# A change to a kernel

A Trainium2 kernel in raw Bass. Each change is traced through the code before it is run; then its result is given, and at the end why.

## The inputs

From the reference program:

~~~python
D_MODEL = 1024
BATCH = 1
SEQ = 256
DEPTH = 1
N_MOD = 6
EPS = 1e-6
GM_CHUNK = 128
GM_HEAD = 128
GM_GROUPS = D_MODEL // GM_HEAD
GM_WIDTH = GM_GROUPS * GM_HEAD
SSM_INNER = 2 * D_MODEL
SSM_HEAD_DIM = 64
SSM_HEADS = SSM_INNER // SSM_HEAD_DIM
SSM_GROUPS = 8
SSM_STATE = 128
SSM_CONV = 4
SSM_CHUNK = 128
CONV_DIM = SSM_INNER + 2 * SSM_GROUPS * SSM_STATE
D_FF = 4 * D_MODEL
IN_SIZES = (GM_WIDTH, GM_WIDTH, SSM_INNER, CONV_DIM, SSM_HEADS, D_MODEL, D_MODEL)
IN_WIDTH = sum(IN_SIZES)
MOBA_HEAD_DIM = 64
MOBA_HEADS = (D_MODEL // 2) // MOBA_HEAD_DIM
MOBA_WIDTH = MOBA_HEADS * MOBA_HEAD_DIM
MOBA_BLOCK = 256
MOBA_TOPK = 3
Q_BLOCK = 128
GLA_HEADS = 4
GLA_VAL_DIM = (D_MODEL // 2) // GLA_HEADS
GLA_KEY_DIM = GLA_VAL_DIM // 2
GLA_VWIDTH = GLA_HEADS * GLA_VAL_DIM
GLA_KWIDTH = GLA_HEADS * GLA_KEY_DIM
GLA_GATE_RANK = 16
GLA_GATE_TAU = 16.0
GLA_CHUNK = 64
MIX_WIDTH = MOBA_WIDTH + GLA_VWIDTH
D_FF_2 = 256 * ((8 * D_MODEL // 3 + 255) // 256)
CONV_WIDTH = 3
def setup_inputs(seed=0):
    out = dict(first_inputs(seed))
    for name, value in second_inputs(seed + 1).items():
        if name != "x":
            out[name + "_2"] = value
    return out
def setup_inputs(seed=0):
    import zlib
    import numpy as np
    out = dict(_drawn_inputs(seed))
    spreads = {}
    factors = {'gm_norm_w': 8.0,
     'gm_bs': 3.605,
     'conv_b': 8.0,
     'd_skip': 5.008,
     'ssm_norm_w': 4.883,
     'attn_norm_g_2': 3.033,
     'b_gate_2': 2.853,
     'gla_norm_g_2': 6.55,
     'ffn_norm_g_2': 3.97,
     'conv_b_2': 4.075,
     'final_norm_g_2': 2.848}
    for name, (base, spread) in spreads.items():
        noise = np.random.default_rng([zlib.crc32(name.encode()), seed]).standard_normal(out[name].shape)
        drawn = base * np.exp(spread * noise) if base else spread * noise
        out[name] = jnp.asarray(drawn.astype(out[name].dtype))
    for name, factor in factors.items():
        out[name] = (out[name] * factor).astype(out[name].dtype)
    return out
~~~

## The kernel

This version passes the check below. Parts that the changes do not touch are left out, as marked.

~~~python
from contextlib import ExitStack, contextmanager
import concourse.bass as bass
from concourse import mybir
ALU = mybir.AluOpType
ACT = mybir.ActivationFunctionType
AX_X = mybir.AxisListType.X
F32 = mybir.dt.float32
F32R = mybir.dt.float32r
U32 = mybir.dt.uint32
P = 128
T = 256
TT = T // P
D = 1024
KT = D // P
EPS = 1e-6
NT = 4
SLOTS = 4
GROUPS_SGU = 8
HEADS = 32
SSD_GROUPS = 8
# ... lines 21 to 36 left out
GROUP, _g = {}, 0
for _name, _c, _n in STAGES:
    GROUP[_name] = _g
    _g += _c * _n
MOD_FIRST = 4
# ... lines 42 to 45 left out
EVAC_XBC, EVAC_ZG, EVAC_FF1, EVAC_IN2, EVAC_UP = 4, 12, 20, 28, 34
# ... lines 47 to 49 left out
def landed_group(g):
    if g < GROUP["zg"]:
        return RAW_FIRST + g
    if g < GROUP["gm"]:
        return RAW_FIRST + GROUP["zg"] + 2 * (g - GROUP["zg"])
    return RAW_FIRST + 8 + g
class Steps:
# ... lines 57 to 63 left out
    def loop(self, trips, per):
        start = self.n
        with self.eng.Fori(0, trips) as i:
            self.base, self.n = i * per + start, 0
            yield i
            assert self.n == per, self.n
        self.base, self.n = 0, start + trips * per
def spread(ap, axis, n):
    ap = ap.unsqueeze(axis)
    shape = list(ap.shape)
    shape[axis] = n
    return ap.broadcast_to(shape)
def two_blocks(nc, panels, x_t, cols_d, square_d, ws_t, bs_rows, wdt_d, wglr_d, wgu_d, rope_d, levels_d, neg_d, out):
    with ExitStack() as ctx:
        def at(name, kb, shape, dt=F32):
            return nc.alloc_sbuf_tensor_at(name, [P] + shape, dt, offset=16896 + int(kb * 1024))
        def sem(name):
            return ctx.enter_context(nc.semaphore(name))
# ... lines 82 to 86 left out
        act_hi = at("act_hi", 56, [KT, T], F32R)
        act_lo = at("act_lo", 64, [KT, T], F32R)
        xbc = at("xbc", 72, [32, T])
        zg = at("zg", 104, [32, T])
# ... lines 91 to 103 stand in the diff
        c_in = at("c_in", 172, [HPG, P])
        state = at("state", 174, [T])
        xw = at("xw", 175, [T])
        b_tok = at("b_tok", 201, [P])
        cbm = at("cbm", 201.5, [2, P])
        tmp_a = at("tmp_a", 160, [KT, T])
        tmp_b = at("tmp_b", 168, [KT, T])
# ... lines 111 to 140 left out
        ones = at("ones", 180.25, [P])
        avg_d = at("avg_d", 180.75, [P])
        avg_g = at("avg_g", 181.25, [P])
# ... lines 144 to 146 left out
        eps = at("eps", 182.625, [1])
        zero8 = at("zero8", 182.6875, [8])
        wst = at("wst", 183, [GROUPS_SGU, P])
        bs_sb = at("bs_sb", 187, [GROUPS_SGU, P])
# ... lines 151 to 160 left out
        dts = at("dts", 194.5, [8, TT, HEADS])
# ... lines 162 to 166 left out
        small = at("small", 204.5, [96])
# ... lines 168 to 170 left out
        upto, after, ident, turn = (square[:, i, :] for i in range(4))
        proj_ps = ctx.enter_context(nc.psum_tensor("proj_ps", [P, 2, NT * T], F32))
        aux = ctx.enter_context(nc.psum_tensor("aux", [P, 4, 512], F32))
# ... lines 174 to 176 left out
        taken = sem("taken")
        used = sem("used")
        evac_act = sem("evac_act")
        evac_dve = sem("evac_dve")
        names = {
            "SP or GpSimd or ACT loads": "cols_in x_in early_in sgu_in late_in",
            "an engine's own steps": "act_step dve_step pool_step",
            "memsets and first conversions": "ready padded c_ready wdt_hi_ok wdt_ok ws_masked exp_a_ok",
            "modulation": "spare_used mod_mm mod_done",
            "RMS norms": "sq_done ms_mm rt_done rs_done nrm_t nrm_hi nrm_lo sqw_done rs_mm ratio_ok res_ok",
            "SGU": "v_ss v_rt v_ready sgu_mm sgu_y sgu_hi sgu_done",
            "dt": "dt_mm dt_abs dt_exp dt_u dt_ln dt_ok wend_mm wend_ok",
# ... lines 189 to 195 stand in the diff
                   "og_mm og_ok og_sq og_ms og_rt gla_f gla_h gla_ok",
            "MoBA": "turn_mm turn_read rope_ok sc_mm max_ok exp_ok p_ok pt_mm pt_ok ym_mm ym_h ym_ok",
            "second MLP": "fpadded fc_pool fc_done fc_silu glu_f glu_h glu_ok",
            "result": "fin_ok stored",
            "a register's wait was carried (read by nobody)": "settled",
        }
        S = {n: sem(n) for line in names.values() for n in line.split()}
        def col(name, k=0, n=1):
            return cols[:, COL[name] + k:COL[name] + k + n]
        def col_at(name, k):
            return cols[:, bass.ds(k + COL[name], 1)]
# ... lines 207 to 229 left out
        def settle(eng):
            eng.sem_inc(S["settled"], 1)
        def flat(ap):
            return ap.rearrange("p a b -> p (a b)")
        @block.gpsimd
        def _(pool):
            step = Steps(pool, S["pool_step"])
# ... lines 237 to 251 left out
            def chunk_taps(c, name, taps):
                for at_col, where, width in ((0, name + "_w", NT * taps), (16, name + "_b", NT)):
                    src = cols[:, bass.ds(c * width + COL[where], width)] if not isinstance(c, int) else col(where, c * width, width)
                    settle(pool)
                    last = nc.gpsimd.tensor_copy(taps_sb[:, at_col:at_col + width], src)
# ... lines 257 to 272 left out
            def ssd_side(g, par):
                pool.wait_ge(S["y_ok"], g + 1)
# ... lines 275 to 277 left out
                nc.gpsimd.tensor_copy(stg[:, par, 3:4], xbc[:, bass.ds(g + 24, 1), :]).then_inc(S["stg_ok"], 1)
                for c in range(2):
# ... lines 280 to 283 left out
                    nc.gpsimd.tensor_tensor(out=a_upto[:, c], in0=spread(dts[:, 1, c, bass.ds(g * HPG, HPG)], 2, P),
                                            in1=spread(upto, 1, HPG), op=ALU.mult).then_inc(S["upto_ok"], 1)
                pool.wait_ge(S["xdt_ok"], g + 1)
                settle(pool)
                nc.gpsimd.tensor_tensor(out=xw[:].rearrange("p (h d) -> p h d", h=HPG),
                                        in0=xdt[:, 0].rearrange("p (h d) -> p h d", h=HPG),
                                        in1=spread(dts[:, 2, 0, bass.ds(g * HPG, HPG)], 2, 64),
                                        op=ALU.mult).then_inc(S["xw_ok"], 1)
                pool.wait_ge(S["ecum_ok"], g + 2)
                nc.gpsimd.tensor_tensor(out=c_in[:], in0=c_in[:], in1=spread(stg[:, par, 3, P:T], 1, HPG),
                                        op=ALU.mult).then_inc(S["cin_ok"], 1)
# ... lines 295 to 305 stand in the diff
                halves = lambda ap: ap.rearrange("p (n m) -> p n m", m=2 * m)
                pool.wait_ge(S["lev_e"], e + 1)
                if e >= 2:
# ... lines 309 to 313 left out
            def fconv_chunk(c, par):
                pool.wait_ge(evac_act, EVAC_UP + c + 1)
# ... lines 316 to 326 left out
        def _(act):
            def split_hi(g, s, rg=None):
                rg = landed_group(g) if rg is None else rg
                act.wait_ge(landed[s], rg * 16 + 16)
                need(act, used, g * SLOTS + (s + 1 - SLOTS))
                nc.scalar.copy(w_hi[:, s, :], raw[:, s, :]).then_inc(hi_done, 1)
            def split_all(g, rg=None):
                for s in range(SLOTS):
                    split_hi(g, s, rg)
            def evac(dst, g, par, func=ACT.Copy):
                act.wait_ge(used, g * SLOTS + SLOTS)
                if not isinstance(g, int):
                    settle(act)
                src = proj_ps[:, par].rearrange("p (n t) -> p n t", n=dst.shape[1])
                if func == ACT.Copy:
                    return nc.scalar.copy(dst, src).then_inc(evac_act, 1)
                return nc.scalar.activation(dst, src, func).then_inc(evac_act, 1)
# ... lines 344 to 355 left out
            def norm_hi(a, shift, beside):
                for k in range(KT):
                    act.wait_ge(S["nrm_t"], KT * a + k + 1)
                    nc.scalar.activation(act_hi[:, k], tmp_a[:, k], ACT.Identity, bias=shift(k)).then_inc(S["nrm_hi"], 1)
# ... lines 360 to 363 left out
            nc.scalar.activation(silu_c[:], col("c", 0, 8), ACT.Silu).then_inc(S["c_ready"], 1)
            nc.scalar.activation(exp_a[:], col("a_log", 0, HEADS), ACT.Exp).then_inc(S["exp_a_ok"], 1)
# ... lines 366 to 371 left out
            nc.scalar.copy(wdt_hi[:], wdt[:]).then_inc(S["wdt_hi_ok"], 1)
            norm_hi(0, lambda k: modc[:, k:k + 1], lambda k: split_hi(0, k // 2) if k % 2 else None)
            for j in range(2):
                split_all(GROUP["v"] + j + 1)
                evac(v_sb[:, :, 512 * j:512 * j + 512], GROUP["v"] + j, j, ACT.Gelu_apprx_tanh)
            act.wait_ge(evac_act, 2)
            for t in range(TT):
                nc.scalar.activation(flat(tmp_b[:, 4 * t:4 * t + 4]), v_sb[:, t], ACT.Square,
# ... lines 380 to 392 stand in the diff
                dst = xbc[:, 4 * c:4 * c + 4] if fixed else xbc[:, bass.ds(c * NT, NT), :]
                settle(act)
                nc.scalar.activation(dst, conv_acc[:, par], ACT.Silu).then_inc(S["xbc_done"], 1)
            def conv_step(c, par, silu=True):
                for s in range(SLOTS):
# ... lines 398 to 403 stand in the diff
            conv_step(1, 1, silu=False)
            with act.Fori(0, 3) as i:
# ... lines 406 to 457 stand in the diff
                act.wait_ge(S["mix_f"], j + 1)
                nc.scalar.copy(act_hi[:, 4 * j:4 * j + 4], zg[:, 16 + 4 * j:20 + 4 * j]).then_inc(S["mix_h"], 1)
            split_all(GROUP["out"] + 1)
# ... lines 461 to 560 left out
            def gate_silu(c, par):
                act.wait_ge(S["fc_done"], c * NT + (NT + NT))
                nc.scalar.activation(fconv_acc[:, par, 0:2], fconv_acc[:, par, 0:2], ACT.Silu).then_inc(S["fc_silu"], 1)
# ... lines 564 to 595 left out
        def _(dve):
            step = Steps(dve, S["dve_step"])
            tt, ts, stt = nc.vector.tensor_tensor, nc.vector.tensor_scalar, nc.vector.scalar_tensor_tensor
            def split_lo(g, s):
                dve.wait_ge(hi_done, g * SLOTS + (s + 1))
                tt(out=w_lo[:, s, :], in0=raw[:, s, :], in1=w_hi[:, s, :].bitcast(F32), op=ALU.subtract).then_inc(taken, 1)
            def split_all(g):
                for s in range(SLOTS):
                    split_lo(g, s)
# ... lines 605 to 615 left out
            def mod_raw_panel(rg, par, s):
                dve.wait_ge(landed[s], rg * 16 + 16)
                mod_panel(raw[:, s], par, s, taken, rg * SLOTS + (s + 1))
            def mod_evac(m):
                dve.wait_ge(S["mod_mm"], m + 1)
                tt(out=modc[:, bass.ds(m * 4, 4)], in0=aux[:, 3, 0:4], in1=cols[:, bass.ds(m * 4 + COL["b_mod"], 4)],
                   op=ALU.add).then_inc(S["mod_done"], 1)
# ... lines 623 to 629 left out
            def norm_apply(a, scale, shift, beside):
                for k in range(KT + 2):
# ... lines 632 to 634 left out
                    if k >= 2:
                        dve.wait_ge(S["nrm_hi"], KT * a + k - 1)
                        stt(out=act_lo[:, k - 2], in0=tmp_a[:, k - 2], scalar=shift(k - 2), in1=act_hi[:, k - 2].bitcast(F32),
                            op0=ALU.add, op1=ALU.subtract).then_inc(S["nrm_lo"], 1)
# ... lines 639 to 646 left out
            def add_residual(j, par, gate=None):
                for nt in range(NT):
                    k = 4 * j + nt
                    src = proj_ps[:, par, nt * T:nt * T + T]
                    if gate is None:
                        last = tt(out=xres[:, k], in0=xres[:, k], in1=src, op=ALU.add)
                    else:
                        last = stt(out=xres[:, k], in0=src, scalar=modc[:, gate + k:gate + k + 1], in1=xres[:, k],
                                   op0=ALU.mult, op1=ALU.add)
                    last.then_inc(S["res_ok"], 1)
            nc.vector.memset(ones[:], 1.0).then_inc(S["ready"], 1)
            nc.vector.memset(avg_d[:], 1.0 / D).then_inc(S["ready"], 1)
            nc.vector.memset(avg_g[:], 1.0 / 256).then_inc(S["ready"], 1)
            nc.vector.memset(avg_v[:], 1.0 / P).then_inc(S["ready"], 1)
# ... lines 661 to 667 stand in the diff
            for s in range(SLOTS):
                mod_raw_panel(0, 0, s)
            for m in range(MOD_SPARE):
                if m == 1:
                    dve.wait_ge(S["mod_mm"], 1)
# ... lines 673 to 678 left out
            dve.wait_ge(S["mod_mm"], 2)
            for s in range(SLOTS):
                mod_raw_panel(1, 1, s)
            dve.wait_ge(S["mod_mm"], MOD_FIRST)
            tt(out=modc[:, 0:16], in0=aux[:, 1, 0:16], in1=col("b_mod", 0, 16), op=ALU.add).then_inc(S["mod_done"], MOD_FIRST)
            dve.wait_ge(S["mod_done"], MOD_FIRST)
            step(ts(out=modc[:, 8:16], in0=modc[:, 8:16], scalar1=1.0, scalar2=None, op0=ALU.add))
            norm_apply(0, lambda k: modc[:, 8 + k:9 + k], lambda k: modc[:, k:k + 1],
# ... lines 687 to 713 stand in the diff
                w = c * (NT * 4) + nt * 4
                step(stt(out=acc, in0=src[:, 1:1 + T], scalar=col_at("conv_w", w + 1), in1=acc, op0=ALU.mult, op1=ALU.add))
                stt(out=acc, in0=src[:, 0:T], scalar=col_at("conv_w", w), in1=acc, op0=ALU.mult,
                    op1=ALU.add).then_inc(S["conv_done"], 1)
            def conv_step(c, par, first=False, last=False):
                for s in range(SLOTS):
                    if not last:
                        split_lo(c + (GROUP["xbc"] + 1), s)
# ... lines 722 to 749 stand in the diff
                   in1=spread(dts[:, 0, :, bass.ds(g * HPG, HPG)], 3, 64), op=ALU.mult).then_inc(S["xdt_ok"], 1)
# ... lines 751 to 806 stand in the diff
                tt(out=ga, in0=ga, in1=gb, op=ALU.add).then_inc(S["mix_f"], 1)
                dve.wait_ge(S["mix_h"], j + 1)
                dve.wait_ge(S["mix_f"], j + 1)
                tt(out=act_lo[:, 4 * j:4 * j + 4], in0=ga, in1=act_hi[:, 4 * j:4 * j + 4].bitcast(F32),
                   op=ALU.subtract).then_inc(S["mix_ok"], 1)
            for j in range(2):
                for s in range(SLOTS - j):
                    split_lo(GROUP["out"] + j + 1, s)
                dve.wait_ge(used, (GROUP["out"] + j + 1) * SLOTS)
# ... lines 816 to 820 left out
            def ff1_step(c, par):
                split_all(c + (GROUP["ff1"] + 1))
                dve.wait_ge(evac_act, c + (EVAC_FF1 + 1))
                tt(out=sq_sb[:, par], in0=relu_sb[:, par], in1=relu_sb[:, par], op=ALU.mult).then_inc(S["sq_ok"], 1)
                dve.wait_ge(S["ffhi_ok"], c + 1)
                tt(out=ff_lo[:, bass.ds(c * NT, NT), :], in0=sq_sb[:, par].rearrange("p (n t) -> p n t", n=NT),
                   in1=ff_hi[:, bass.ds(c * NT, NT), :].bitcast(F32), op=ALU.subtract).then_inc(S["ff_ok"], 1)
# ... lines 828 to 847 left out
            for k in range(KT):
                last = stt(out=xres[:, k], in0=xres[:, k], scalar=col("final_norm_w", k), in1=rs_ps, op0=ALU.mult, op1=ALU.mult)
# ... lines 850 to 1003 left out
        def _(pe):
            mm = nc.tensor.matmul
            def panel(g, s, par, x_hi, x_lo, k0=0, first=False, last=False, rg=None, ks=2, release=1):
                rg = landed_group(g) if rg is None else rg
                pe.wait_ge(taken, rg * SLOTS + (s + 1))
                for nt in range(NT):
                    dst = proj_ps[:, par, nt * T:nt * T + T]
                    for k in range(ks):
                        hi = w_hi[:, s, k * 512 + nt * P:k * 512 + nt * P + P]
                        lo = w_lo[:, s, k * 512 + nt * P:k * 512 + nt * P + P]
                        xh, xl = x_hi[:, k0 + k], x_lo[:, k0 + k]
                        mm(dst, hi, xh, start=first and k == 0 and nt % 2 == 0, stop=False, skip_group_check=True)
                        mm(dst, hi, xl, start=False, stop=False, skip_group_check=True)
                        ins = mm(dst, lo, xh, start=False, stop=last and k == ks - 1, skip_group_check=True)
                ins.then_inc(used, release)
            def chunk(g, par, rg=None, x_ready=None):
                for s in range(SLOTS):
                    if x_ready:
                        pe.wait_ge(x_ready[0], x_ready[1] + 2 * s + 2)
                    panel(g, s, par, act_hi, act_lo, 2 * s, s == 0, s == SLOTS - 1, rg)
            def token_panel(g, s, par):
                pe.wait_ge(taken, landed_group(g) * SLOTS + (s + 1))
                for t in range(TT):
                    dst = proj_ps[:, par, t * 512:t * 512 + 512]
                    for k in range(2):
# ... lines 1029 to 1032 left out
                        ins = mm(dst, xl, wh, start=False, stop=s == SLOTS - 1 and k == 1)
# ... lines 1034 to 1039 left out
            def mean_square(n, j, weighted=False):
                for k in range(4 * j, 4 * j + 4):
                    for w, (sq, done) in enumerate(((tmp_b, "sq_done"), (tmp_a, "sqw_done"))[:1 + weighted]):
                        pe.wait_ge(S[done], (0 if w else KT * n) + k + 1)
                        for t in range(TT):
                            ins = mm(aux[:, 2, w * TT + t:w * TT + t + 1], sq[:, k, t * P:t * P + P], avg_d[:, 0:1],
                                     start=k + w + t == 0, stop=k == KT - 1, skip_group_check=True)
                if j == 1:
                    ins.then_inc(S["ms_mm"], 1)
            def row_of(n):
                pe.wait_ge(S["rs_done"], n + 1)
                mm(aux[:, 3, 0:T], ones[:], flat(diag[:]), start=True, stop=True).then_inc(S["rs_mm"], 1)
            def mod_sum(dst, par):
                for nt in range(NT):
                    ins = mm(dst[:, nt:nt + 1], mod_acc[:, par, nt * P:nt * P + P], ones[:, 0:1], start=True, stop=True)
                ins.then_inc(S["mod_mm"], 1)
            pe.wait_ge(S["ready"], N_READY)
            pe.wait_ge(taken, SLOTS)
# ... lines 1058 to 1062 left out
            pe.wait_ge(S["spare_used"], 2 * SLOTS)
            mod_sum(aux[:, 1, 8:12], 0)
            row_of(0)
            pe.wait_ge(taken, 2 * SLOTS)
# ... lines 1067 to 1075 stand in the diff
                    xh, xl = (a[:, k, t * P:t * P + P] for a in (act_hi, act_lo))
                    dst = aux[:, 0, t * HEADS:t * HEADS + HEADS]
                    mm(dst, xh, wdt_hi[:, k], start=k == 0, stop=False)
# ... lines 1079 to 1092 stand in the diff
            for g in range(GROUPS_SGU):
                for c in range(TT):
                    ins = mm(aux[:, g // 2, (g % 2) * T + c * P:(g % 2) * T + c * P + P], v_sb[:, c, g * P:g * P + P],
# ... lines 1096 to 1106 stand in the diff
                for c in range(2):
                    for pair in range(2):
                        ins = nc.tensor.transpose(aux[:, 0, c * T + pair * P:c * T + pair * P + P], x[:, pair, c * P:c * P + P], ident)
                ins.then_inc(S["t_mm"], 1)
                pe.wait_ge(S["state_ok"], g + 1)
                nc.tensor.transpose(aux[:, 1, T:T + P], b[:, 0:P], ident)
                for c in range(2):
                    ins = mm(aux[:, 1, c * P:c * P + P], b[:, c * P:c * P + P], c_t[:, c * P:c * P + P], start=True, stop=True)
                ins.then_inc(S["cb_mm"], 1)
                for c in range(2):
                    pe.wait_ge(S["upto_ok"], g * 2 + (c + 1))
# ... lines 1118 to 1124 stand in the diff
                mm(aux[:, 0], ones[:], flat(a_upto[:, 1]), start=True, stop=True).then_inc(S["cum_mm"], 1)
                zg_panel(2)
# ... lines 1127 to 1132 stand in the diff
                for h in range(HPG):
                    mm(y(h, 0), xdt[:, 0, 64 * h:64 * h + 64], decay[:, 0, h], start=True, stop=True)
                zg_panel(3)
                pe.wait_ge(S["m_ok"], g * 2 + 2)
                pe.wait_ge(S["state_ok"], g + 2)
                pe.wait_ge(S["cin_ok"], g + 1)
                for h in range(HPG):
# ... lines 1140 to 1165 stand in the diff
                    for s in range(SLOTS):
                        pe.wait_ge(S["yb_ok"], (8 * g + 2 * s) // 4 + 1)
                        panel(GROUP["ssm"] + 2 * j + g, s, j, yb_hi, yb_lo, 8 * g + 2 * s, g == 0 and s == 0, g == 1 and s == 3)
            for j in range(2):
                pe.wait_ge(evac_dve, 3 + j)
# ... lines 1171 to 1178 left out
            with pe.Fori(0, 4) as i:
                for par in range(2):
                    c = i * 2 + par
                    pe.wait_ge(evac_act, c + (EVAC_FF1 - 1))
                    chunk(c + GROUP["ff1"], par, c + landed_group(GROUP["ff1"]), (S["nrm_lo"], KT))
            for j in range(2):
                pe.wait_ge(evac_act, EVAC_FF1 + 7 + j)
# ... lines 1186 to 1200 left out
            for k in range(KT):
# ... lines 1202 to 1204 left out
                ins = mm(dst, wglr_lo[:, k], act_hi[:, k], start=False, stop=k == KT - 1)
# ... lines 1206 to 1368 left out
        "gm_norm_w": tiles(w["gm_norm_w"][0]), "ssm_norm_w": tiles(w["ssm_norm_w"][0]),
        "d_skip": tiles(np.repeat(w["d_skip"][0], 64)), "final_norm_w": tiles(w["final_norm_w"]), "c": tiles(w["c"][0]),
# ... lines 1371 to 1406 left out
~~~

## The check

Each version is built for the chip and then run in the instruction-level simulator with its race detector on. The run must end, and the outputs must be finite and agree with the reference within bounds. A version can fail by a data race, a semaphore race, a deadlock, NaN or inf, wrong values, a read of memory that it has not written, or a refusal by the build. The simulator fills memory that was never written with NaN and refuses most reads of bytes that still belong to an earlier tile.

## Change 1, to the kernel above

~~~diff
--- before.py
+++ after.py
@@ -91,13 +91,16 @@
         u_sb = at("u_sb", 136, [KT, T])
         v_sb = at("v_sb", 144, [TT, D])
         ya_hi = at("ya_hi", 144, [KT, T], F32R)
-        ya_lo = at("ya_lo", 152, [KT, T], F32R)
+        ya_lo = at("ya_lo", 136, [KT, T], F32R)
+        sgu_t = at("sgu_t", 104, [KT, T])
         yb_hi = at("yb_hi", 104, [16, T], F32R)
         yb_lo = at("yb_lo", 88, [16, T], F32R)
-        group_rs = at("group_rs", 136, [8, T])
+        g_diag = at("g_diag", 152, [4, 4, P])
+        g_sq = at("g_sq", 202.5, [2, T])
+        g_stat = at("g_stat", 200.5, [2, SSD_GROUPS, TT])
         conv_acc = at("conv_acc", 152, [2, NT, T])
         conv_in = at("conv_in", 160, [2, NT, T + 3])
-        stg = at("stg", 136, [2, 4, T])
+        stg = at("stg", 152, [2, 4, T])
         a_upto = at("a_upto", 160, [2, HPG, P])
         decay = at("decay", 164, [2, HPG, P])
         xdt = at("xdt", 168, [2, T])
@@ -189,7 +192,7 @@
             "convolution": "conv_pool conv_done xbc_done",
             "SSD": "stg_ok upto_ok xw_ok cin_ok t_mm cb_mm seg_mm cum_mm st_mm y_mm xdt_ok cbm_ok m_ok y_ok "
                    "btok_ok decay_ok ecum_ok state_ok",
-            "gated group norm": "silu_z sig_ok g_ok g2_ok gsum_mm grt_ok yb_f yb_h yb_ok",
+            "gated group norm": "silu_z sig_ok g_ok g2_ok gs_mm gs_ok grt_ok gdiag_ok grow_mm yb_f yb_h yb_ok",
             "mixers' sum": "mix_f mix_h mix_ok",
             "first MLP": "sq_ok ffhi_ok ff_ok",
             "GLA": "wglr_hi_ok wglr_ok glr_mm glr_ok gate_mm gx_abs gx_exp gx_u gx_ln g_log lev_d lev_e lev_x lev_mm lev_ok "
@@ -295,11 +298,11 @@
             pool.wait_ge(S["xbc_done"], 8 + 1)
             pool.wait_ge(S["dt_ok"], 1)
             pool.wait_ge(S["wend_ok"], 1)
-            pool.wait_ge(S["sgu_y"], 2)
-            pool.wait_ge(S["sgu_done"], 1)
-            with pool.Fori(0, 4) as i:
-                ssd_side(i * 2, 0)
+            ssd_side(0, 0)
+            with pool.Fori(0, 3) as i:
                 ssd_side(i * 2 + 1, 1)
+                ssd_side(i * 2 + 2, 0)
+            ssd_side(7, 1)
             q_all = flat(gqk[:, 0:2])
             k_all = flat(gqk[:, 2:4])
             for e, m in enumerate(LEVELS + [P]):
@@ -380,13 +383,19 @@
                                      accum_out=small[:, t:t + 1]).then_inc(S["v_ss"], 1)
             act.wait_ge(S["v_ss"], 2)
             nc.scalar.activation(small[:, 2:4], small[:, 0:2], ACT.Sqrt, bias=eps[:], scale=1.0 / D).then_inc(S["v_rt"], 1)
-            for j in range(2):
-                split_all(GROUP["u"] + j + 1)
-                evac(u_sb[:, 4 * j:4 * j + 4], GROUP["u"] + j, j, ACT.Gelu_apprx_tanh)
-            act.wait_ge(S["dt_abs"], 1)
-            nc.scalar.activation(dts[:, 5], dts[:, 4], ACT.Exp, scale=-1.0).then_inc(S["dt_exp"], 1)
-            act.wait_ge(S["dt_u"], 1)
-            nc.scalar.activation(dts[:, 7], dts[:, 6], ACT.Ln).then_inc(S["dt_ln"], 1)
+            for s in range(SLOTS):
+                split_hi(GROUP["u"] + 1, s)
+                if s == 0:
+                    act.wait_ge(S["dt_abs"], 1)
+                    nc.scalar.activation(dts[:, 5], dts[:, 4], ACT.Exp, scale=-1.0).then_inc(S["dt_exp"], 1)
+                if s == 1:
+                    act.wait_ge(S["dt_u"], 1)
+                    nc.scalar.activation(dts[:, 7], dts[:, 6], ACT.Ln).then_inc(S["dt_ln"], 1)
+            evac(u_sb[:, 0:4], GROUP["u"], 0, ACT.Gelu_apprx_tanh)
+            act.wait_ge(S["wend_mm"], 1)
+            nc.scalar.activation(dts[:, 2, 0], aux[:, 1, 0:HEADS], ACT.Exp).then_inc(S["wend_ok"], 1)
+            split_all(GROUP["u"] + 2)
+            evac(u_sb[:, 4:8], GROUP["u"] + 1, 1, ACT.Gelu_apprx_tanh)
             act.wait_ge(S["padded"], 1)
             def conv_silu(c, par, fixed):
                 act.wait_ge(S["conv_done"], c * NT + (NT + NT))
@@ -398,6 +407,9 @@
                     split_hi(c + (GROUP["xbc"] + 1), s, c + (landed_group(GROUP["xbc"]) + 1))
                     if silu and s == 1:
                         conv_silu(c - 2, par, False)
+                if isinstance(c, int) and c == 0:
+                    act.wait_ge(S["sgu_y"], 2)
+                    nc.scalar.copy(ya_hi[:], u_sb[:]).then_inc(S["sgu_hi"], 1)
                 need(act, S["conv_done"], c * NT)
                 evac(conv_in[:, par, :, 3:3 + T], c + GROUP["xbc"], par)
             conv_step(0, 0, silu=False)
@@ -406,52 +418,69 @@
                 conv_step(i * 2 + 2, 0)
                 conv_step(i * 2 + 3, 1)
             conv_silu(6, 0, True)
-            conv_silu(7, 1, True)
-            act.wait_ge(S["wend_mm"], 1)
-            nc.scalar.activation(dts[:, 2, 0], aux[:, 0, 0:HEADS], ACT.Exp).then_inc(S["wend_ok"], 1)
-            act.wait_ge(S["sgu_y"], 2)
-            nc.scalar.copy(ya_hi[:], u_sb[:]).then_inc(S["sgu_hi"], 1)
             act.wait_ge(S["sgu_done"], 1)
             act.wait_ge(S["wdt_ok"], 1)
-            act.wait_ge(S["dt_mm"], 1)
             for dst, src in ((rope_sb, rope_d), (level_sb, levels_d), (neg_sb, neg_d), (wgu, wgu_d), (wglr, wglr_d)):
                 act.dma_start(dst[:], src).then_inc(S["late_in"], 16)
-            def ssd_act(g, par):
+            zg0 = landed_group(GROUP["zg"])
+            split_all(GROUP["zg"] + 1)
+            evac(zg[:, 0:4], GROUP["zg"], 0)
+            conv_silu(7, 1, True)
+            def gate_silu(g):
+                z = zg[:, bass.ds(g * 2, 2), :]
+                settle(act)
+                nc.scalar.activation(z, z, ACT.Silu).then_inc(S["silu_z"], 1)
+            def gated_square(g):
+                act.wait_ge(S["g_ok"], g + 1)
+                act.wait_ge(S["gs_mm"], g + 1)
+                settle(act)
+                nc.scalar.activation(g_sq[:], xbc[:, bass.ds(g * 2, 2), :], ACT.Square).then_inc(S["g2_ok"], 1)
+            def group_mean(g):
+                act.wait_ge(S["gs_mm"], g + 2)
+                settle(act)
+                nc.scalar.copy(g_stat[:, 0, bass.ds(g, 1)].rearrange("p a t -> p (a t)"), aux[:, 1, 3 * P:3 * P + TT]
+                                      ).then_inc(S["gs_ok"], 1)
+            def ssd_act(g, par, first=False, last=False):
                 act.wait_ge(S["cb_mm"], g + 1)
                 nc.scalar.copy(b_tok[:], aux[:, 1, T:T + P]).then_inc(S["btok_ok"], 1)
                 for c in range(2):
                     act.wait_ge(S["seg_mm"], g * 2 + (c + 3))
                     nc.scalar.activation(flat(decay[:, c]), aux[:, 2 + c], ACT.Exp).then_inc(S["decay_ok"], 1)
-                nxt, landed_nxt = g + (GROUP["zg"] + 1), g * 2 + (landed_group(GROUP["zg"]) + 2)
+                nxt = g + (GROUP["zg"] + 2)
+                landed_nxt = landed_group(nxt) if last else g * 2 + (zg0 + 4)
                 split_hi(nxt, 0, landed_nxt)
                 act.wait_ge(S["cum_mm"], g + 2)
                 nc.scalar.activation(flat(c_in[:]), aux[:, 0], ACT.Exp).then_inc(S["ecum_ok"], 1)
+                if not first:
+                    gated_square(g - 1)
                 split_hi(nxt, 1, landed_nxt)
+                if not first:
+                    group_mean(g - 1)
                 act.wait_ge(S["st_mm"], g + 1)
                 nc.scalar.copy(state[:], aux[:, 1, 0:T]).then_inc(S["state_ok"], 1)
                 split_hi(nxt, 2, landed_nxt)
                 split_hi(nxt, 3, landed_nxt)
-                evac(zg[:, bass.ds(g * NT, NT), :], g + GROUP["zg"], par)
-            with act.Fori(0, 4) as i:
-                ssd_act(i * 2, 0)
+                if not last:
+                    evac(zg[:, bass.ds(g * NT + NT, NT), :], g + (GROUP["zg"] + 1), 1 - par)
+                gate_silu(g)
+            ssd_act(0, 0, first=True)
+            with act.Fori(0, 3) as i:
                 ssd_act(i * 2 + 1, 1)
-            act.wait_ge(evac_act, EVAC_ZG + 8)
-            for q in range(4):
-                nc.scalar.activation(zg[:, 4 * q:4 * q + 4], zg[:, 4 * q:4 * q + 4], ACT.Silu).then_inc(S["silu_z"], 1)
-            nc.scalar.activation(zg[:, 16:32], zg[:, 16:32], ACT.Sigmoid).then_inc(S["sig_ok"], 1)
-            split_hi(GROUP["gm"] + 1, 0)
-            for q in range(4):
-                act.wait_ge(S["g_ok"], q + 1)
-                nc.scalar.activation(zg[:, 4 * q:4 * q + 4], xbc[:, 4 * q:4 * q + 4], ACT.Square).then_inc(S["g2_ok"], 1)
-            for s in range(1, SLOTS):
-                split_hi(GROUP["gm"] + 1, s)
-            for q in range(4):
-                act.wait_ge(S["gsum_mm"], q + 1)
-                nc.scalar.activation(flat(group_rs[:, 2 * q:2 * q + 2]), aux[:, q], ACT.Sqrt, bias=eps[:]).then_inc(S["grt_ok"], 1)
+                ssd_act(i * 2 + 2, 0)
+            ssd_act(7, 1, last=True)
+            gated_square(7)
+            group_mean(7)
+            nc.scalar.activation(zg[:, 16:24], zg[:, 16:24], ACT.Sigmoid).then_inc(S["sig_ok"], 1)
+            split_hi(GROUP["ssm"], 0)
+            act.wait_ge(S["gs_ok"], SSD_GROUPS + 1)
+            nc.scalar.activation(g_stat[:, 1], g_stat[:, 0], ACT.Sqrt, bias=eps[:]).then_inc(S["grt_ok"], 1)
+            split_hi(GROUP["ssm"], 1)
+            nc.scalar.activation(zg[:, 24:32], zg[:, 24:32], ACT.Sigmoid).then_inc(S["sig_ok"], 1)
             for q in range(4):
                 act.wait_ge(S["yb_f"], q + 1)
                 nc.scalar.copy(yb_hi[:, 4 * q:4 * q + 4], xbc[:, 4 * q:4 * q + 4]).then_inc(S["yb_h"], 1)
-            split_all(GROUP["ssm"])
+                if q < 2:
+                    split_hi(GROUP["ssm"], q + 2)
             for j in range(2):
                 split_all(GROUP["ssm"] + 2 * j + 1)
                 split_all(GROUP["ssm"] + 2 * j + 2)
@@ -661,7 +690,7 @@
             nc.vector.memset(eps[:], EPS).then_inc(S["ready"], 1)
             nc.vector.memset(zero8[:], 0.0).then_inc(S["ready"], 1)
             for n, (name, credit) in enumerate((("conv_done", NT), ("xbc_done", 1), ("seg_mm", 2), ("cum_mm", 1), ("ecum_ok", 1),
-                                                ("state_ok", 1), ("y_ok", 2), ("fc_done", NT), ("glu_f", 1))):
+                                                ("state_ok", 1), ("y_ok", 2), ("gs_mm", 1), ("gs_ok", 1), ("fc_done", NT), ("glu_f", 1))):
                 nc.vector.memset(junk[:, n:n + 1], 0.0).then_inc(S[name], credit)
             dve.wait_ge(S["cols_in"], 16)
             dve.wait_ge(S["c_ready"], 1)
@@ -687,27 +716,43 @@
                        lambda k: split_lo(0, k // 2) if k % 2 else None)
             dve.wait_ge(S["wdt_hi_ok"], 1)
             tt(out=wdt_lo[:], in0=wdt[:], in1=wdt_hi[:].bitcast(F32), op=ALU.subtract).then_inc(S["wdt_ok"], 1)
-            for g in range(1, GROUP["xbc"] + 1):
+            for g in range(1, GROUP["u"] + 1):
                 split_all(g)
-                if g == 3:
-                    dve.wait_ge(S["v_rt"], 1)
-                    step(nc.vector.reciprocal(small[:, 4:6], small[:, 2:4]))
-                    for t in range(TT):
-                        ts(out=v_sb[:, t], in0=v_sb[:, t], scalar1=small[:, 4 + t:5 + t], scalar2=None,
-                           op0=ALU.mult).then_inc(S["v_ready"], 1)
+            u1 = GROUP["u"] + 1
             dve.wait_ge(S["dt_mm"], 1)
             step(tt(out=dts[:, 3], in0=aux[:, 0, 0:TT * HEADS].rearrange("p (t h) -> p t h", t=TT),
                     in1=spread(col("dt_bias", 0, HEADS), 1, TT), op=ALU.add))
             stt(out=dts[:, 4], in0=dts[:, 3], scalar=-1.0, in1=dts[:, 3], op0=ALU.mult, op1=ALU.max).then_inc(S["dt_abs"], 1)
+            split_lo(u1, 0)
             dve.wait_ge(S["dt_exp"], 1)
             ts(out=dts[:, 6], in0=dts[:, 5], scalar1=1.0, scalar2=None, op0=ALU.add).then_inc(S["dt_u"], 1)
+            split_lo(u1, 1)
             dve.wait_ge(S["dt_ln"], 1)
             softplus_rest(dts[:, 5], dts[:, 6], dts[:, 7], dts[:, 4])
             step(stt(out=dts[:, 0], in0=dts[:, 3], scalar=0.0, in1=dts[:, 7], op0=ALU.max, op1=ALU.add))
             dve.wait_ge(S["exp_a_ok"], 1)
             stt(out=dts[:, 1], in0=dts[:, 0], scalar=-1.0, in1=spread(exp_a[:], 1, TT), op0=ALU.mult,
                 op1=ALU.mult).then_inc(S["dt_ok"], 1)
+            split_lo(u1, 2)
+            dve.wait_ge(S["v_rt"], 1)
+            step(nc.vector.reciprocal(small[:, 4:6], small[:, 2:4]))
+            for t in range(TT):
+                ts(out=v_sb[:, t], in0=v_sb[:, t], scalar1=small[:, 4 + t:5 + t], scalar2=None,
+                   op0=ALU.mult).then_inc(S["v_ready"], 1)
+            split_lo(u1, 3)
             nc.vector.memset(conv_in[:, :, :, 0:3], 0.0).then_inc(S["padded"], 1)
+            split_all(GROUP["xbc"])
+            dve.wait_ge(S["sgu_in"], 32)
+            dve.wait_ge(evac_act, EVAC_XBC)
+            for g in range(GROUPS_SGU):
+                if g % 2 == 0:
+                    dve.wait_ge(S["sgu_mm"], g // 2 + 1)
+                last = stt(out=sgu_t[:, g].rearrange("p (c i) -> p c i", c=TT),
+                           in0=aux[:, g // 2, (g % 2) * T:(g % 2) * T + T].rearrange("p (c i) -> p c i", c=TT),
+                           scalar=col("gm_norm_w", g), in1=spread(bs_sb[:, g], 1, TT), op0=ALU.mult, op1=ALU.add)
+            last.then_inc(S["sgu_y"], 1)
+            dve.wait_ge(S["sgu_y"], 1)
+            tt(out=u_sb[:], in0=u_sb[:], in1=sgu_t[:], op=ALU.mult).then_inc(S["sgu_y"], 1)
             def last_taps(c, par, nt):
                 dve.wait_ge(S["conv_pool"], c * NT + (nt + 1))
                 acc, src = conv_acc[:, par, nt], conv_in[:, par, nt]
@@ -722,28 +767,22 @@
                     if not first:
                         last_taps(c - 1, 1 - par, s)
             conv_step(0, 0, first=True)
+            dve.wait_ge(S["sgu_hi"], 1)
+            dve.wait_ge(S["sgu_y"], 2)
+            tt(out=ya_lo[:], in0=u_sb[:], in1=ya_hi[:].bitcast(F32), op=ALU.subtract).then_inc(S["sgu_done"], 1)
             conv_step(1, 1)
             with step.loop(3, 2 * NT) as i:
                 conv_step(i * 2 + 2, 0)
                 conv_step(i * 2 + 3, 1)
-            conv_step(8, 0, last=True)
-            dve.wait_ge(S["sgu_in"], 32)
-            dve.wait_ge(evac_act, EVAC_XBC)
-            dve.wait_ge(S["xbc_done"], 9)
-            for g in range(GROUPS_SGU):
-                if g % 2 == 0:
-                    dve.wait_ge(S["sgu_mm"], g // 2 + 1)
-                last = stt(out=tmp_b[:, g].rearrange("p (c i) -> p c i", c=TT),
-                           in0=aux[:, g // 2, (g % 2) * T:(g % 2) * T + T].rearrange("p (c i) -> p c i", c=TT),
-                           scalar=col("gm_norm_w", g), in1=spread(bs_sb[:, g], 1, TT), op0=ALU.mult, op1=ALU.add)
-            last.then_inc(S["sgu_y"], 1)
-            dve.wait_ge(S["sgu_y"], 1)
-            tt(out=u_sb[:], in0=u_sb[:], in1=tmp_b[:], op=ALU.mult).then_inc(S["sgu_y"], 1)
-            dve.wait_ge(S["sgu_hi"], 1)
-            dve.wait_ge(S["sgu_y"], 2)
-            tt(out=ya_lo[:], in0=u_sb[:], in1=ya_hi[:].bitcast(F32), op=ALU.subtract).then_inc(S["sgu_done"], 1)
-            def ssd_dve(g, par):
-                rg = g * 2 + (landed_group(GROUP["zg"]) + 1)
+            zg0 = landed_group(GROUP["zg"])
+            dve.wait_ge(S["mod_mm"], MOD_FIRST - 1)
+            for s in range(SLOTS):
+                mod_raw_panel(zg0 + 1, 0, s)
+            for s in range(SLOTS):
+                split_lo(GROUP["zg"] + 1, s)
+                last_taps(7, 1, s)
+            mod_evac(MOD_FIRST)
+            def ssd_dve(g, par, first=False, last=False):
                 dve.wait_ge(S["t_mm"], g + 1)
                 tt(out=xdt[:].rearrange("p c (h d) -> p c h d", h=HPG),
                    in0=aux[:, 0].rearrange("p (c h d) -> p c h d", c=2, h=HPG),
@@ -751,56 +790,65 @@
                 dve.wait_ge(S["btok_ok"], g + 1)
                 tt(out=cbm[:], in0=aux[:, 1, 0:2 * P].rearrange("p (c i) -> p c i", c=2), in1=spread(upto, 1, 2),
                    op=ALU.mult).then_inc(S["cbm_ok"], 1)
-                dve.wait_ge(S["mod_mm"], g + (MOD_FIRST - 1))
+                dve.wait_ge(S["mod_mm"], g + MOD_FIRST)
                 for c in range(2):
-                    mod_raw_panel(rg, par, 2 * c)
-                    mod_raw_panel(rg, par, 2 * c + 1)
+                    if not last:
+                        mod_raw_panel(g * 2 + (zg0 + 3), 1 - par, 2 * c)
+                        mod_raw_panel(g * 2 + (zg0 + 3), 1 - par, 2 * c + 1)
                     dve.wait_ge(S["decay_ok"], g * 2 + (c + 1))
                     dve.wait_ge(S["cbm_ok"], g + 1)
                     tt(out=decay[:, c], in0=decay[:, c], in1=spread(cbm[:, c], 1, HPG), op=ALU.mult).then_inc(S["m_ok"], 1)
                 for s in range(SLOTS):
-                    split_lo(g + (GROUP["zg"] + 1), s)
+                    split_lo(g + (GROUP["zg"] + 2), s)
                 dve.wait_ge(S["y_mm"], g + 1)
                 for pair in range(2):
-                    last = stt(out=xbc[:, bass.ds(g * 2 + pair, 1), :].rearrange("p a t -> p (a t)"), in0=stg[:, par, pair],
-                               scalar=col_at("d_skip", g * 2 + pair), in1=aux[:, 2, pair * T:pair * T + T],
-                               op0=ALU.mult, op1=ALU.add)
-                last.then_inc(S["y_ok"], 1)
-                mod_evac(g + MOD_FIRST)
-            with step.loop(4, 2 * SLOTS) as i:
-                ssd_dve(i * 2, 0)
+                    last_y = stt(out=xbc[:, bass.ds(g * 2 + pair, 1), :].rearrange("p a t -> p (a t)"), in0=stg[:, par, pair],
+                                 scalar=col_at("d_skip", g * 2 + pair), in1=aux[:, 2, pair * T:pair * T + T],
+                                 op0=ALU.mult, op1=ALU.add)
+                last_y.then_inc(S["y_ok"], 1)
+                if not last:
+                    mod_evac(g + (MOD_FIRST + 1))
+                dve.wait_ge(S["silu_z"], g + 1)
+                dve.wait_ge(S["y_ok"], g + 3)
+                y = xbc[:, bass.ds(g * 2, 2), :]
+                tt(out=y, in0=y, in1=zg[:, bass.ds(g * 2, 2), :], op=ALU.mult).then_inc(S["g_ok"], 1)
+            ssd_dve(0, 0, first=True)
+            with step.loop(3, 2 * SLOTS) as i:
                 ssd_dve(i * 2 + 1, 1)
+                ssd_dve(i * 2 + 2, 0)
+            ssd_dve(7, 1, last=True)
             dve.wait_ge(S["mod_done"], 12)
             step(ts(out=modc[:, 32:40], in0=modc[:, 32:40], scalar1=1.0, scalar2=None, op0=ALU.add))
-            dve.wait_ge(S["y_ok"], 2 + SSD_GROUPS)
+            def branch_gm(j):
+                dve.wait_ge(S["sig_ok"], 1)
+                dve.wait_ge(used, (GROUP["gm"] + j + 1) * SLOTS)
+                tt(out=zg[:, 16 + 4 * j:20 + 4 * j], in0=zg[:, 16 + 4 * j:20 + 4 * j],
+                   in1=proj_ps[:, j].rearrange("p (n t) -> p n t", n=NT), op=ALU.mult).then_inc(evac_dve, 1)
+            branch_gm(0)
+            dve.wait_ge(S["grt_ok"], 1)
+            step(nc.vector.reciprocal(g_stat[:, 1], g_stat[:, 1]))
             for q in range(4):
-                dve.wait_ge(S["silu_z"], q + 1)
-                tt(out=xbc[:, 4 * q:4 * q + 4], in0=xbc[:, 4 * q:4 * q + 4], in1=zg[:, 4 * q:4 * q + 4],
-                   op=ALU.mult).then_inc(S["g_ok"], 1)
-            split_all(GROUP["gm"] + 1)
+                tt(out=g_diag[:, q], in0=spread(ident, 1, 4), in1=spread(g_stat[:, 1, 2 * q:2 * q + 2].rearrange("p g t -> p (g t)"), 2, P),
+                   op=ALU.mult).then_inc(S["gdiag_ok"], 1)
+            split_lo(GROUP["ssm"], 0)
             for q in range(4):
-                dve.wait_ge(S["grt_ok"], q + 1)
-                step(nc.vector.reciprocal(group_rs[:, 2 * q:2 * q + 2], group_rs[:, 2 * q:2 * q + 2]))
+                dve.wait_ge(S["grow_mm"], q + 1)
                 for k in range(4 * q, 4 * q + 4):
-                    last = stt(out=xbc[:, k], in0=xbc[:, k], scalar=col("ssm_norm_w", k), in1=group_rs[:, k // 2],
-                               op0=ALU.mult, op1=ALU.mult)
+                    last = stt(out=xbc[:, k], in0=xbc[:, k], scalar=col("ssm_norm_w", k),
+                               in1=aux[:, q, (k // 2 % 2) * T:(k // 2 % 2) * T + T], op0=ALU.mult, op1=ALU.mult)
                 last.then_inc(S["yb_f"], 1)
+                if q < 3:
+                    split_lo(GROUP["ssm"], q + 1)
                 dve.wait_ge(S["yb_h"], q + 1)
+                dve.wait_ge(S["yb_f"], q + 1)
                 tt(out=yb_lo[:, 4 * q:4 * q + 4], in0=xbc[:, 4 * q:4 * q + 4], in1=yb_hi[:, 4 * q:4 * q + 4].bitcast(F32),
                    op=ALU.subtract).then_inc(S["yb_ok"], 1)
-                if q == 1:
-                    dve.wait_ge(S["sig_ok"], 1)
-                    dve.wait_ge(used, (GROUP["gm"] + 1) * SLOTS)
-                    tt(out=zg[:, 16:20], in0=zg[:, 16:20], in1=proj_ps[:, 0].rearrange("p (n t) -> p n t", n=NT),
-                       op=ALU.mult).then_inc(evac_dve, 1)
-            split_all(GROUP["ssm"])
-            dve.wait_ge(used, (GROUP["gm"] + 2) * SLOTS)
-            tt(out=zg[:, 20:24], in0=zg[:, 20:24], in1=proj_ps[:, 1].rearrange("p (n t) -> p n t", n=NT),
-               op=ALU.mult).then_inc(evac_dve, 1)
+            branch_gm(1)
             for j in range(2):
                 split_all(GROUP["ssm"] + 2 * j + 1)
                 split_all(GROUP["ssm"] + 2 * j + 2)
                 ga, gb = zg[:, 16 + 4 * j:20 + 4 * j], zg[:, 24 + 4 * j:28 + 4 * j]
+                dve.wait_ge(S["sig_ok"], 2)
                 dve.wait_ge(used, (GROUP["ssm"] + 2 * j + 2) * SLOTS)
                 tt(out=gb, in0=gb, in1=proj_ps[:, j].rearrange("p (n t) -> p n t", n=NT), op=ALU.mult).then_inc(evac_dve, 1)
                 dve.wait_ge(evac_dve, 3 + j)
@@ -1067,9 +1115,6 @@
             mod_sum(aux[:, 1, 12:16], 1)
             for j in range(2):
                 chunk_tokens(GROUP["v"] + j, j, (S["nrm_lo"], 0))
-            for j in range(2):
-                pe.wait_ge(evac_act, j + 1)
-                chunk(GROUP["u"] + j, j)
             pe.wait_ge(S["wdt_ok"], 1)
             for t in range(TT):
                 for k in range(KT):
@@ -1079,14 +1124,13 @@
                     mm(dst, xh, wdt_lo[:, k], start=False, stop=False)
                     ins = mm(dst, xl, wdt_hi[:, k], start=False, stop=k == KT - 1)
             ins.then_inc(S["dt_mm"], 1)
-            with pe.Fori(0, 4) as i:
-                for par in range(2):
-                    c = i * 2 + par
-                    pe.wait_ge(evac_act, c + (EVAC_XBC - 1))
-                    chunk(c + GROUP["xbc"], par, c + landed_group(GROUP["xbc"]))
+            pe.wait_ge(evac_act, 1)
+            chunk(GROUP["u"], 0)
             pe.wait_ge(S["dt_ok"], 1)
             pe.wait_ge(S["early_in"], 32)
-            mm(aux[:, 0, 0:HEADS], after, dts[:, 1, 0], start=True, stop=True).then_inc(S["wend_mm"], 1)
+            mm(aux[:, 1, 0:HEADS], after, dts[:, 1, 0], start=True, stop=True).then_inc(S["wend_mm"], 1)
+            pe.wait_ge(evac_act, 2)
+            chunk(GROUP["u"] + 1, 1)
             pe.wait_ge(S["v_ready"], 2)
             pe.wait_ge(S["ws_masked"], 1)
             pe.wait_ge(S["wend_ok"], 1)
@@ -1096,11 +1140,33 @@
                              wst[:, g], start=True, stop=True)
                 if g % 2:
                     ins.then_inc(S["sgu_mm"], 1)
-            def ssd(g, par):
-                zg_panel = lambda s: panel(g + GROUP["zg"], s, par, act_hi, act_lo, 2 * s, s == 0, s == SLOTS - 1,
-                                           g * 2 + landed_group(GROUP["zg"]))
+            with pe.Fori(0, 4) as i:
+                for par in range(2):
+                    c = i * 2 + par
+                    pe.wait_ge(evac_act, c + (EVAC_XBC - 1))
+                    chunk(c + GROUP["xbc"], par, c + landed_group(GROUP["xbc"]))
+            zg0 = landed_group(GROUP["zg"])
+            pe.wait_ge(evac_act, EVAC_ZG - 1)
+            chunk(GROUP["zg"], 0)
+            pe.wait_ge(S["sgu_y"], 1)
+            pe.wait_ge(taken, (zg0 + 2) * SLOTS)
+            mod_sum(aux[:, 3, 0:4], 0)
+            def group_sum(g):
+                pe.wait_ge(S["g2_ok"], g + 1)
+                pe.wait_ge(S["gs_ok"], g + 1)
+                for k in range(2):
+                    for t in range(TT):
+                        ins = mm(aux[:, 1, 3 * P + t:3 * P + t + 1], g_sq[:, k, t * P:t * P + P], avg_g[:, 0:1],
+                                 start=k + t == 0, stop=k == 1, skip_group_check=True)
+                ins.then_inc(S["gs_mm"], 1)
+            def ssd(g, par, first=False, last=False):
+                x_hi, x_lo = (ya_hi, ya_lo) if last else (act_hi, act_lo)
+                zg_panel = lambda s: panel(g + (GROUP["zg"] + 1), s, 1 - par, x_hi, x_lo, 2 * s, s == 0, s == SLOTS - 1,
+                                           g * 2 + (zg0 + 2))
                 x, b, c_t = stg[:, par, 0:2], stg[:, par, 2], stg[:, par, 3]
-                pe.wait_ge(evac_act, g + (EVAC_ZG - 1))
+                pe.wait_ge(evac_act, g + EVAC_ZG)
+                if last:
+                    pe.wait_ge(S["sgu_done"], 1)
                 zg_panel(0)
                 pe.wait_ge(S["stg_ok"], g + 1)
                 pe.wait_ge(S["ecum_ok"], g + 1)
@@ -1118,7 +1184,7 @@
                     if c == 0:
                         pe.wait_ge(S["y_ok"], g + 2)
                     else:
-                        pe.wait_ge(S["mod_done"], g + MOD_FIRST)
+                        pe.wait_ge(S["mod_done"], g + (MOD_FIRST + 1))
                     mm(aux[:, 2 + c], after, flat(a_upto[:, c]), start=True, stop=True).then_inc(S["seg_mm"], 1)
                 zg_panel(1)
                 pe.wait_ge(S["xdt_ok"], g + 1)
@@ -1127,6 +1193,8 @@
                 pe.wait_ge(S["xw_ok"], g + 1)
                 pe.wait_ge(S["btok_ok"], g + 1)
                 pe.wait_ge(S["cbm_ok"], g + 1)
+                if not first:
+                    group_sum(g - 1)
                 mm(aux[:, 1, 0:T], b_tok[:], xw[:], start=True, stop=True).then_inc(S["st_mm"], 1)
                 y = lambda h, c: aux[64 * (h % 2):64 * (h % 2) + 64, 2, (h // 2) * T + c * P:(h // 2) * T + c * P + P]
                 pe.wait_ge(S["m_ok"], g * 2 + 1)
@@ -1140,26 +1208,23 @@
                     mm(y(h, 1), xdt[:, 1, 64 * h:64 * h + 64], decay[:, 1, h], start=True, stop=False)
                     ins = mm(y(h, 1), state[:, 64 * h:64 * h + 64], c_in[:, h], start=False, stop=True)
                 ins.then_inc(S["y_mm"], 1)
-                pe.wait_ge(taken, g * (2 * SLOTS) + (landed_group(GROUP["zg"]) + 2) * SLOTS)
-                mod_sum(aux[:, 3, 0:4], par)
-            pe.wait_ge(S["sgu_y"], 1)
-            with pe.Fori(0, 4) as i:
-                ssd(i * 2, 0)
+                if not last:
+                    pe.wait_ge(taken, g * (2 * SLOTS) + (zg0 + 4) * SLOTS)
+                    mod_sum(aux[:, 3, 0:4], 1 - par)
+            ssd(0, 0, first=True)
+            with pe.Fori(0, 3) as i:
                 ssd(i * 2 + 1, 1)
-            pe.wait_ge(S["sgu_done"], 1)
-            for j in range(2):
-                pe.wait_ge(evac_act, EVAC_ZG + 7 + j)
-                for s in range(SLOTS):
-                    panel(GROUP["gm"] + j, s, j, ya_hi, ya_lo, 2 * s, s == 0, s == SLOTS - 1)
-                if j == 0:
-                    pe.wait_ge(S["mod_done"], 12)
-                    for grp in range(8):
-                        pe.wait_ge(S["g2_ok"], grp // 2 + 1)
-                        for k in range(2):
-                            ins = mm(aux[:, grp // 2, (grp % 2) * T:(grp % 2) * T + T], avg_g[:], zg[:, 2 * grp + k],
-                                     start=k == 0, stop=k == 1)
-                        if grp % 2:
-                            ins.then_inc(S["gsum_mm"], 1)
+                ssd(i * 2 + 2, 0)
+            ssd(7, 1, last=True)
+            pe.wait_ge(evac_act, EVAC_ZG + 8)
+            for s in range(SLOTS):
+                panel(GROUP["gm"] + 1, s, 1, ya_hi, ya_lo, 2 * s, s == 0, s == SLOTS - 1)
+                if s == 0:
+                    group_sum(7)
+                for q in ((), (), (0, 1), (2, 3))[s]:
+                    pe.wait_ge(S["gdiag_ok"], q + 1)
+                    pe.wait_ge(*((S["ecum_ok"], 9), (S["gs_ok"], 9), (S["y_ok"], 10), (S["mod_done"], 12))[q])
+                    mm(aux[:, q], ones[:], flat(g_diag[:, q]), start=True, stop=True).then_inc(S["grow_mm"], 1)
             for j in range(2):
                 pe.wait_ge(evac_dve, j + 1)
                 for g in range(2):
~~~

### Trace

1. The hunks, in order.
- Layout: `ya_lo` 152→136 KiB (onto `u_sb`); new `sgu_t` (104), `g_diag` (152), `g_sq` (202.5), `g_stat` (200.5); `stg` 136→152; `group_rs` removed.
- Semaphores: `gsum_mm` replaced by `gs_mm gs_ok gdiag_ok grow_mm`.
- Pool: waits on `sgu_y`, `sgu_done` removed; loop peeled to 0, 1..6, 7.
- ACT: dt steps and the `wend` exp move beside the u chunks (now `aux[:, 1]`); the `ya_hi` copy moves into conv step 0; zg chunk 0 is evacuated early; new `gate_silu`, `gated_square`, `group_mean`; sigmoid split in two.
- DVE: credits `gs_mm`, `gs_ok`; dt and SGU work earlier; gating per group; `g_diag` built; `branch_gm`.
- PE: u, dt, wend, SGU reordered; `group_sum` into `aux[:, 1, 384:386]`; zg panels shifted by one; `grow_mm` rows.

2. Space. `g_sq` is 2×256×4 = 2048 bytes, 202.5 to 204.5, after `cbm` (201.5, 1024 bytes) and up to `small` at 204.5. `g_stat` is 128 bytes at 200.5, below `b_tok` at 201. What else lies at 200.5 is in lines left out. No tensor ends above the old top.

3. `evac_act` counts. v gives 1, 2; u gives 3, 4; xbc chunk c gives 5+c, up to 12; zg chunk n gives 13+n, up to 20. PE writes zg chunk 0 (par 0) after count 11, the evacuation of xbc chunk 6 (par 0). `ssd(g)` writes par 1−par after `g + EVAC_ZG`: g=0 needs 12 (xbc 7, par 1); g=3 needs 15 (chunk 2, par 0, for chunk 4); g=7 needs 19 (chunk 6, par 0). gm1 needs 20 (chunk 7, par 1). All match.

4. Landed groups. For `ssd(7)` the panel uses 14+zg0+2 = zg0+16; `landed_group(gm)` = RAW_FIRST+8+GROUP["zg"]+8, the same, given eight zg chunks. Its `taken`: two splits per group after zg, the mod panels at odd groups. Consistent.

5. Early PSUM use. The dt sums in bank 0 are read by DVE before `dt_ok` and `v_ready`, which PE waits on before the SGU matmuls. `wend` in bank 1 overwrites the first mod sums, read by DVE before `nrm_lo`; the SGU matmuls wait `wend_ok`. The mod sum in bank 3 waits `sgu_y` 1. Closed.

6. `ya_lo` on `u_sb`. The subtraction is elementwise in place and waits `sgu_hi` 1 and `sgu_y` 2, so ACT's read of `u_sb` is done. `ya_hi` on `v_sb`: `sgu_y` follows `sgu_mm` 4, the last read of `v_sb`. `sgu_t` on `zg`: the first zg evacuation on ACT follows `sgu_done`.

7. `stg` on `conv_acc` (152 to 160). Pool waits `xbc_done` 9; with credit 1, that is the eighth silu, `conv_silu(7, 1, True)`, the last reader of `conv_acc`. `g_diag` on `stg`: written after `grt_ok`, which follows `gs_ok` 9, `gs_mm` 9, `g2_ok` 8, `g_ok` 8, `y_ok` 10, `y_mm` 8. All readers of `stg` are behind that chain.

8. Gating. `gate_silu(g)` reads and rewrites `zg[:, 2g:2g+2]`, from chunk g//2. The removed block held `act.wait_ge(evac_act, EVAC_ZG + 8)`; `gate_silu` has only `settle`. Is the evacuation ordered another way? For g=0, chunk 0 gives count 13. PE's `ssd(0)` waits 12 only. In `ssd_act(0)` ACT waits `cb_mm`, `seg_mm`, `cum_mm`, `st_mm`, `used`. `cb_mm` follows `stg_ok` from Pool, which waited `xbc_done` 9, raised by `conv_silu(7)` on ACT, issued after the evacuation. The Trainium skill, PSUM page, gives ScalarE's queue as strict FIFO; whether completion of the later silu counts as completion of the earlier copy is likely but not stated. For g=1, `ssd(1)` waits 13 and `cb_mm` 2 carries it. For g=2, chunk 1 is count 14 = `2 + EVAC_ZG`. For g≥2 the need is 13+g//2 ≤ 12+g. Only g=0 rests on queue order.

9. Sigmoids. `zg[:, 16:24]` is chunks 4, 5 (17, 18), covered through `ssd(7)`'s wait 19 and `cb_mm` 8. `zg[:, 24:32]` is chunks 6, 7 (19, 20). PE waits 20 before `group_sum(7)`, and `group_mean(7)` waits `gs_mm` 9. Closed.

10. `g_sq` ring. `gated_square(g)` waits `gs_mm` g+1, that is `group_sum(g−1)` done (credit 1). `group_sum(g)` waits `g2_ok` g+1 and `gs_ok` g+1, the copy of group g−1. For g=7: 8, 8, and `group_mean(7)` waits 9. Counts agree.

11. Bank 1 within a group. `group_sum(g−1)` follows `btok_ok` and `cbm_ok`, so earlier readers of bank 1 are done. Its `start` clears bits only, and no open group lives there. Next on PE stands `mm(aux[:, 1, 0:T], b_tok[:], xw[:])`, with no wait between it and `group_sum`. Does anything hold it against `group_mean`? Run g=1: `group_sum(0)` raises `gs_mm` to 2. ACT's `group_mean(0)` waits `gs_mm` 2 and reads `aux[:, 1, 384:386]` on all 128 partitions. The state matmul writes columns 0:256 of the same bank, all partitions, straight after the increment. PE waits `gs_ok` only at the head of `group_sum` (value 1, the credit); `gs_ok` 2 is first awaited in `ssd(2)`. ACT waits `st_mm` 2 only after `group_mean(0)`. So the ScalarE read and the TensorE write are unordered in both directions.

12. Which bank? `proj_ps` is 2×1024 fp32, four banks; each `aux[:, i]` is 512 fp32, one 2 KiB bank. The Trainium skill, PSUM page, states that two engines on one bank × quadrant collide even at disjoint columns, and that guards go by bank. The pair of step 11 is such a conflict, repeated for g=1..7. The bytes differ, so values in a simulator could stay right if banks were not tracked.

13. Deadlock? `gated_square(g−1)` needs `g_ok` g, from `ssd_dve(g−1)`, which needs `silu_z` g at the end of `ssd_act(g−1)`. That evacuation waits `used` from `zg_panel(3)` of `ssd(g−1)`, whose splits come earlier on ACT and DVE. PE's `group_sum` comes after `zg_panel(2)`, needing `split_lo` s=2 on DVE, hence `split_hi(nxt, 2)`. Slot bookkeeping matters here: `ssd(g)` consumes group zg+g+1, split in `ssd_act(g−1)`, so panel 2 is already split. `split_hi(nxt, 1)` needs `used` from `zg_panel(1)`, earlier on PE. No cycle.

14. Tail. `grow_mm` q writes bank q after `ecum_ok` 9, `gs_ok` 9, `y_ok` 10, `mod_done` 12; bank 1's last `state` copy precedes `group_mean(7)` on ACT. `mod_done`: 4, +1, +7 = 12. `g_diag[:, q]` is ident × reciprocal root per (group, token tile); the ones-matmul spreads it to columns (g, t, i), matching `(k // 2 % 2) * T`. Operands are fp32, one PSUM input per DVE instruction.

15. Weighing. The unordered ScalarE read and TensorE write on bank `aux[:, 1]` stand on every schedule from `ssd(1)`. The `gate_silu(0)` read without its own `evac_act` wait comes earlier and is only possible; it is the same class. Counts, space and values otherwise hold. The run should stop on a data race.

Verdict before the run: it fails with a data race (chance of passing: 14 in 100).

### Result

The version failed with a data race.

~~~text
PsumBankConflict: PSUM bank conflict (core 0): Activation READ(aux) and the earlier PE WRITE(aux) both use PSUM bank 5, partitions 0-31, and nothing orders them: the earlier instruction is PE instruction #1464 and engine Activation is only synchronized with PE instructions through #1463.
Prior Instruction I-5020 :  PE Matmult out=[dt.float32@aux_set+512:[[2048, 128], [1, 256]]] in=[dt.float32@xw_76_set:[[256, 128], [1, 256]], dt.float32@b_tok_77_set:[[128, 128], [1, 128]]] start_tensor_calc=True stop_tensor_calc=True tile_size=(128, 128) tile_position=(0, 0)  update:S[st_mm]++1
Current Instruction I-1123 : ACT TensorCopy out=[dt.float32@g_stat_67_set:R[Activation_tmp_1126][[32, 128], [1, 2]]] in=[dt.float32@aux_set+896:[[2048, 128], [1, 2]]]  update:S[gs_ok]++1
Prior Instruction Traceback:
  File 
~~~

## Trying a fix

Steps 11 and 12 found it. The later access, I-1123 with `update:S[gs_ok]++1`, is the copy in `group_mean`, from `aux_set+896` (512 + 3 * 128). The earlier one, I-5020, PE #1464 with `S[st_mm]`, is the state matmul; Activation is covered only through #1463. Between `group_sum(g - 1)` and that matmul, PE must wait for `gs_ok` g + 1.

~~~diff
--- before.py
+++ after.py
@@ -1196,4 +1196,5 @@
                 if not first:
                     group_sum(g - 1)
+                    pe.wait_ge(S["gs_ok"], g + 1)
                 mm(aux[:, 1, 0:T], b_tok[:], xw[:], start=True, stop=True).then_inc(S["st_mm"], 1)
                 y = lambda h, c: aux[64 * (h % 2):64 * (h % 2) + 64, 2, (h // 2) * T + c * P:(h // 2) * T + c * P + P]
~~~

Credit 1 plus the copies of groups 0 to g - 1 make `gs_ok` g + 1, so the state matmul follows the read. ACT's copy needs `split_hi(nxt, 1)`, freed by `zg_panel(1)` earlier on PE, and never `st_mm`, so no cycle appears. The tail already waits `gs_ok` 9. `gate_silu(0)` seems carried by `xbc_done` and `cb_mm`. What remains is a later fault that this one hid, likely around left-out tensors near `g_stat`, or a value error. Chance of passing: 81 in 100.

The patched version passed the check.

The patched version passed; it was not run on a chip. The patch cures the fault: PE now holds the state matmul, and what stands after it in PE's queue, until `group_mean`'s copy is done, which on ACT also stands behind `split_hi(nxt, 1)`. "never `st_mm`" is too wide: for every g from 1 on, ACT's queue passes the `act.wait_ge(S["st_mm"], g + 1)` of the previous group's `ssd_act` first. Only the current group's matmul is not needed, so there is still no cycle. The likely fault around left-out tensors was a guess, and none showed.

## Why change 1 failed

The rule is in the message and in the Trainium skill, PSUM page: two engines on one bank × quadrant must be ordered, even at disjoint columns.

Before the change, the state matmul was safe: the bank's readers were covered by `btok_ok` and `cbm_ok` before it and by `st_mm` after it.

A chip would be harmed if the two overlap: the page gives `PSUM_COLLISION`, status 1004, and mostly wrong data for the colliding reader (not run).

The trace in hindsight. Steps 11 and 12 decided it, naming the exact pair and the bank rule.

One phrase in step 11 is false: "PE waits `gs_ok` only at the head of `group_sum`". PE also waits on `(S["gs_ok"], 9)` before the second `grow_mm` matmul. This has no bearing on the pair.

The doubt of step 8, `gate_silu(0)` without its own `evac_act` wait, stands unchanged in the patched version; the checker accepts it, which settles nothing about the chip. Step 12's aside on untracked banks is settled: the checker tracks them.

Step 4 ("given eight zg chunks") and step 2 (neighbours at 200.5) rested on left-out lines.

To carry over. When a small result is placed in spare columns of a PSUM bank already in use, look at the other accesses to that bank, here the PE instruction that follows its matmul: the reader must be ordered against every access, read or write, by another engine to that bank × quadrant, not only against the matmul that produced its columns.
